# A change to a kernel

A Trainium2 kernel in raw Bass. Each change is traced through the code before it is run; then its result is given, and at the end why.

## The inputs

From the reference program:

~~~python
D_MODEL = 1024
BATCH = 1
SEQ = 1024
DEPTH = 1
N_META = 16
EPS = 1e-6
MLA_HEADS = 8
MLA_NOPE = 64
MLA_ROPE = 32
MLA_V = 64
Q_LORA = 384
KV_LORA = 256
ROPE_BASE = 10000.0
Q_BLOCK = 128
MLA_WIDTH = MLA_HEADS * MLA_V
HG_HEADS = 4
HG_DK = 128
HG_DV = 128
HG_CHUNK = 64
HG_FWIDTH = HG_HEADS * HG_DK
HG_WIDTH = HG_HEADS * HG_DV
N_GROUPS = 8
EXPERTS_PER_GROUP = 8
N_EXPERTS = N_GROUPS * EXPERTS_PER_GROUP
TOP_K = 2
D_EXPERT = 256
MOE_BLOCK = 128
IN_SIZES = (Q_LORA, KV_LORA, MLA_ROPE, HG_FWIDTH, HG_FWIDTH, HG_WIDTH, HG_WIDTH, D_MODEL, D_MODEL)
D_IN = sum(IN_SIZES)
kernel_name = 'hybrid_mla_hgrn2_hiermoe_block'
_drawn_inputs = setup_inputs
def setup_inputs(seed: int = 0) -> dict:
    key = jax.random.key(seed)
    ks = jax.random.split(key, 24)
    f32 = jnp.float32
    def nrm(k, shape, scale):
        return jax.random.normal(k, shape, f32) * scale
    def gain(k, shape):
        return 1.0 + 0.02 * jax.random.normal(k, shape, f32)
    return {
        'x': nrm(ks[0], (BATCH, SEQ, D_MODEL), 1.0),
        'meta_tokens': nrm(ks[1], (N_META, D_MODEL), 1.0),
        'attn_norm': gain(ks[2], (DEPTH, D_MODEL)),
        'w_in': nrm(ks[3], (DEPTH, D_MODEL, D_IN), D_MODEL ** -0.5),
        'q_norm': gain(ks[4], (DEPTH, Q_LORA)),
        'w_uq': nrm(ks[5], (DEPTH, Q_LORA, MLA_HEADS * (MLA_NOPE + MLA_ROPE)), Q_LORA ** -0.5),
        'kv_norm': gain(ks[6], (DEPTH, KV_LORA)),
        'w_ukv': nrm(ks[7], (DEPTH, KV_LORA, MLA_HEADS * (MLA_NOPE + MLA_V)), KV_LORA ** -0.5),
        'lb_table': nrm(ks[8], (DEPTH + 1, HG_FWIDTH), 0.5),
        'hg_norm': gain(ks[9], (DEPTH, HG_WIDTH)),
        'w_br_mla': nrm(ks[10], (DEPTH, MLA_WIDTH, D_MODEL), MLA_WIDTH ** -0.5),
        'w_br_hgrn': nrm(ks[11], (DEPTH, HG_WIDTH, D_MODEL), HG_WIDTH ** -0.5),
        'b_gate': nrm(ks[12], (DEPTH, 2, D_MODEL), 0.02),
        'w_out': nrm(ks[13], (DEPTH, D_MODEL, D_MODEL), D_MODEL ** -0.5),
        'ffn_norm': gain(ks[14], (DEPTH, D_MODEL)),
        'w_group': nrm(ks[15], (DEPTH, D_MODEL, N_GROUPS), D_MODEL ** -0.5),
        'b_group': nrm(ks[16], (DEPTH, N_GROUPS), 0.01),
        'w_route': nrm(ks[17], (DEPTH, D_MODEL, N_EXPERTS), D_MODEL ** -0.5),
        'b_route': nrm(ks[18], (DEPTH, N_EXPERTS), 0.01),
        'w1': nrm(ks[19], (DEPTH, N_EXPERTS, D_MODEL, D_EXPERT), D_MODEL ** -0.5),
        'w3': nrm(ks[20], (DEPTH, N_EXPERTS, D_MODEL, D_EXPERT), D_MODEL ** -0.5),
        'w2': nrm(ks[21], (DEPTH, N_EXPERTS, D_EXPERT, D_MODEL), D_EXPERT ** -0.5),
        'final_norm': gain(ks[22], (D_MODEL,)),
    }
def setup_inputs(seed=0):
    import zlib
    import numpy as np
    out = dict(_drawn_inputs(seed))
    spreads = {}
    factors = {'attn_norm': 3.287,
     'q_norm': 8.0,
     'kv_norm': 8.0,
     'hg_norm': 15.547,
     'b_gate': 6.649,
     'b_group': 36.88,
     'b_route': 39.944,
     'final_norm': 7.975,
     'ffn_norm': 8.0,
     'w_group': 2.729,
     'w_route': 2.915,
     'w1': 2.715}
    for name, (base, spread) in spreads.items():
        noise = np.random.default_rng([zlib.crc32(name.encode()), seed]).standard_normal(out[name].shape)
        drawn = base * np.exp(spread * noise) if base else spread * noise
        out[name] = __import__('jax').numpy.asarray(drawn.astype(out[name].dtype))
    for name, factor in factors.items():
        out[name] = (out[name] * factor).astype(out[name].dtype)
    return out
~~~

## The kernel

This version passes the check below. Parts that the changes do not touch are left out, as marked.

~~~python
from contextlib import ExitStack
import numpy as np
import concourse.bass as bass
from concourse import mybir
F32 = mybir.dt.float32
F32R = mybir.dt.float32r
I32 = mybir.dt.int32
U32 = mybir.dt.uint32
ACT = mybir.ActivationFunctionType
ALU = mybir.AluOpType
AX = mybir.AxisListType
P = 128
D = 1024
DK = D // P
SEQ = 1024
# ... lines 16 to 20 left out
NOPE, VD, HEADS = 64, 64, 8
QH = NOPE + ROPE
# ... lines 23 to 30 left out
C_HG = C_HI + 512
C_GM = C_HG + 512
GROUPS, PER_GROUP, EXPERTS, DE = 8, 8, 64, 256
ROWS = 4
# ... lines 35 to 41 stand in the diff
THIRDS = [(0, 352), (352, 352), (704, NT - 704)]
SWAP = [(i + ROPE // 2) % ROPE for i in range(ROPE)]
class Steps:
    def __init__(self, eng, sem):
        self.eng, self.sem, self.base, self.k = eng, sem, 0, 0
    def mark(self, ins):
        ins.then_inc(self.sem, 1)
        self.k += 1
    def link(self, ins):
        self.mark(ins)
# ... lines 52 to 71 left out
def semaphores(nc, phase):
# ... lines 73 to 77 left out
    def sem(name):
        made.append(nc.alloc_semaphore(name=name))
# ... lines 80 to 84 left out
def settle(eng, g):
    eng.sem_inc(g.settled, 1)
# ... lines 87 to 90 left out
def phase_project(nc, g):
    NCH = SEQ // CH
    NB = 2 * DK
    with ExitStack() as ph:
        sb = lambda n, s, d=F32: ph.enter_context(nc.sbuf_tensor(n, s, d))
# ... lines 96 to 120 left out
        right = lambda n, sh: g.qkv.enter_context(nc.sbuf_tensor(n, sh, F32, side="right"))
# ... lines 122 to 131 left out
        x_in = [sem(f"h_x_in{b}") for b in range(4)]
# ... lines 133 to 161 left out
        bank = lambda i, a=0, n=512, rows=P: g.ps[0:rows, i * 512 + a:i * 512 + a + n]
# ... lines 163 to 198 left out
        def _(sp):
            def load_x(n):
                rows, col = place(ORDER[n])
                if rows == META:
                    sp.dma_start(x[xbuf(n)][0:META, :], g.meta_tokens).then_inc(x_in[xbuf(n)], 16)
                else:
                    sp.dma_start(x[xbuf(n)], g.x[0, col - META:col - META + P, :]).then_inc(x_in[xbuf(n)], 16)
            def load_w(J):
# ... lines 207 to 212 left out
                elif kind in "VK":
                    part = kv_src[:, :, :, NOPE:P] if kind == "V" else kv_src[:, :, :, 0:NOPE]
                    for j in range(2):
                        sp.dma_start(flat[:, j * 512:(j + 1) * 512].rearrange("p (h c) -> p h c", h=HEADS),
                                     part[:, j, :, :]).then_inc(w_in[J % 2], 16)
                else:
                    part = q_src[:, :, :, NOPE:QH] if kind == "R" else q_src[:, :, 4 * r:4 * r + 4, 0:NOPE]
                    size = HEADS * ROPE
                    for j in range(3):
                        sp.dma_start(flat[:, j * size:(j + 1) * size].rearrange("p (h c) -> p h c", h=part.shape[2]),
                                     part[:, j, :, :]).then_inc(w_in[J % 2], 16)
            load_x(0)
            sp.dma_start(gain, g.attn_norm[0:1, :].to_broadcast([P, D])).then_inc(gain_in, 16)
# ... lines 226 to 257 left out
        def _(pool):
            pool.memset(g.ident[:, :], 0.0).then_inc(consts, 1)
# ... lines 260 to 282 left out
        def _(act):
            def sums(n):
                rows, _ = place(ORDER[n])
                act.wait_ge(x_in[xbuf(n)], 16 * (sum(xbuf(m) == xbuf(n) for m in range(n)) + 1))
# ... lines 287 to 291 left out
            def high_u(n):
                rows, col = place(ORDER[n])
                for y in range(2):
                    act.wait_ge(u_tr, 2 * n + y + 1)
                    src = bank(4 + 2 * (n % 2) + y).rearrange("p (j t) -> p j t", j=4)
                    act.activation(g.uTh[:, 4 * y:4 * y + 4, col:col + rows], src[:, :, 0:rows], ACT.Copy).then_inc(uh_ok, 1)
            def split(J):
# ... lines 299 to 301 left out
                act.activation(used(wh, J), used(w, J), ACT.Copy).then_inc(wh_ok, 1)
            def piece(J, n):
# ... lines 304 to 306 left out
                src = bank(p % 3, 0, m)
                act.wait_ge(mm, p + 1)
                if kind == "f":
                    if r:
                        act.wait_ge(b_ok, 3 * r)
                    act.activation(f[:, c:c + m], src, ACT.Sigmoid).then_inc(sig_f, 1)
                elif kind == "i":
                    if r >= 2:
                        act.wait_ge(lo_ok, 2 * (r - 1))
                    act.activation(vt[:, c:c + m], src, ACT.Copy).then_inc(vt_ok, 1)
                elif kind == "q":
                    act.activation(q[:, c:c + m], src, ACT.Sigmoid).then_inc(sig_q, 1)
                elif kind == "g":
                    act.activation(gt[r % 2][:, c:c + m], src, ACT.Sigmoid).then_inc(sig_g, 1)
                elif kind in "ck":
# ... lines 322 to 324 left out
                    act.activation(raw[j][:, c:c + m], src, ACT.Copy).then_inc(raw_ok, 1)
                elif kind == "p":
                    if n == 0:
                        act.wait_ge(m_ok, 4 * HG)
                    act.activation(kpe[0:ROPE, c:c + m], bank(p % 3, 0, m, ROPE), ACT.Copy).then_inc(p_ok, 1)
                elif kind == "s":
                    if r >= 2:
                        act.wait_ge(sg_out[r % 2], 16 * (r // 2))
                    act.activation(sg[r % 2][:, c:c + m], src, ACT.Sigmoid, bias=bias[:, r:r + 1]).then_inc(sg_ok, 1)
                elif kind == "V":
# ... lines 335 to 338 left out
                    act.activation(g.V[0:rows, :, n, :], bank(p % 3, 0, 512, rows).rearrange("p (h c) -> p h c", h=HEADS),
                                   ACT.Copy).then_inc(hv_ok, 1)
                elif kind in "KN":
                    head = 2 * (n // 3) if kind == "K" else 4 * r + 2 * (n // 2)
                    for b in range(2):
                        src = g.ps[NOPE * b:NOPE * (b + 1), (p % 3) * 512:(p % 3) * 512 + m]
# ... lines 345 to 444 left out
        def _(dve):
# ... lines 446 to 455 left out
            def low_u(n):
                rows, col = place(ORDER[n])
                for y in range(2):
                    dve.wait_ge(uh_ok, 2 * n + y + 1)
                    src = bank(4 + 2 * (n % 2) + y).rearrange("p (j t) -> p j t", j=4)
# ... lines 461 to 533 left out
            def squares_n(z):
# ... lines 535 to 537 left out
                for j in NORM_TILES[z]:
# ... lines 539 to 542 left out
                    else:
                        c.link(dve.tensor_tensor(sq_part[:, 0:width], one, one, ALU.mult))
                        ins = dve.tensor_tensor(sq[:, 0:width], sq[:, 0:width], sq_part[:, 0:width], ALU.add)
# ... lines 546 to 549 left out
            def normed_n(z):
# ... lines 551 to 553 left out
                for j in NORM_TILES[z]:
                    one = raw[j][:, 0:width]
                    ins = dve.scalar_tensor_tensor(out=one, in0=one, scalar=lgain[:, j:j + 1], in1=rt[:, 0:width],
# ... lines 557 to 559 left out
            def low_n(z):
                width = NORM_HI[z].shape[2]
                dve.wait_ge(ns_ok, 2)
                for j in NORM_TILES[z]:
                    dve.wait_ge(nh_ok, j + 1)
                    hi, lo = (t[z][:, j - NORM_TILES[z][0], :] for t in (NORM_HI, NORM_LO))
                    ins = dve.tensor_tensor(lo, raw[j][:, 0:width], hi.bitcast(F32), ALU.subtract)
                    if j == NORM_TILES[z][-1]:
                        ins.then_inc(nl_ok, 1)
            def rotated_q(n):
# ... lines 570 to 573 left out
                src = bank(p % 3)
# ... lines 575 to 582 left out
                ins = dve.tensor_tensor(rope_q[r][:, cols], rope_q[r][:, cols], turned_q[:, cols], ALU.add)
# ... lines 584 to 670 left out
        def _(pe):
# ... lines 672 to 750 left out
            def turn(r, t):
                if t == 0:
                    pe.wait_ge(m_ok, 4 * r + 1)
                    pe.wait_ge(kdn_ok, 9 * r + 1)
                else:
                    pe.wait_ge(s_ok, STEPS * r + 4 * (t - 1) + 1)
                pe.transpose(bank(TB, 0, P), kd[:, META + t * P:META + (t + 1) * P], g.ident[:, :]).then_inc(ktr, 1)
# ... lines 758 to 858 left out
def phase_attention(nc, g):
    with ExitStack() as ph:
        sb = lambda n, s, d=F32: ph.enter_context(nc.sbuf_tensor(n, s, d))
# ... lines 862 to 875 left out
        PAIRS, REST = HEADS // 2, 2
        S_BANK, T_BANK, O_BANK, R_BANK = (0, 2), 4, 6, 4
        rows = lambda i: P - META if i == 0 else P
# ... lines 879 to 906 left out
        def _(act):
# ... lines 908 to 938 left out
            for k, (n, i) in enumerate(steps):
# ... lines 940 to 948 left out
                if k == 1:
                    act.wait_ge(ro_mm, 1)
                    act.activation(g.omTh[:, :, SEQ - META:SEQ],
                                   g.ps[:, (O_BANK + 1) * 512:(O_BANK + 1) * 512 + PAIRS * META].rearrange(
                                       "p (n q) -> p n q", q=META), ACT.Copy).then_inc(rh_ok, 1)
# ... lines 954 to 1016 left out
        def _(pe):
# ... lines 1018 to 1026 left out
            def turn(k, b):
                n, i = steps[k]
                pe.wait_ge(nrm_ok[b], k + 1)
                for gi, grp in enumerate(groups(i)):
                    if i >= 4 and b == 1:
                        pe.wait_ge(pa_ok, g_before[k] + gi + 1)
                    for x, t in enumerate(grp):
                        ins = pe.transpose(g.ps[:, (T_BANK + tbank(i, b, gi)) * 512 + x * P:
                                                (T_BANK + tbank(i, b, gi)) * 512 + x * P + rows(i)],
                                           pr[b][0:rows(i), t * P:(t + 1) * P], g.ident[0:rows(i), 0:rows(i)])
                    ins.then_inc(p_tr[b], 1)
# ... lines 1038 to 1106 left out
def phase_merge(nc, g):
    with ExitStack() as ph:
        sb = lambda n, s, d=F32: ph.enter_context(nc.sbuf_tensor(n, s, d))
# ... lines 1110 to 1113 left out
        gate = [sb(f"e_gate{b}", [P, 2, SEQ]) for b in range(2)]
# ... lines 1115 to 1123 left out
        bank = lambda i: g.ps[:, i * 512:(i + 1) * 512]
# ... lines 1125 to 1127 left out
        def _(sp):
            def load_w(n, b):
                for r in range(2):
                    sp.dma_start(w[b][:, r, :, :], br[r][:, :, bass.ds(n * P, P)]).then_inc(w_in[b], 16)
            def load_gates(n, b):
                for r in range(2):
                    sp.dma_start(gate[b][:, r, :], g.gates[bass.ds(n * P + r * D, P), :]).then_inc(gate_in[b], 16)
            def store(n, b):
                sp.wait_ge(m_ok, n + 1)
                sp.dma_start(g.merged[bass.ds(n * P, P), :], m[b][:, :]).then_inc(stored[b], 16)
# ... lines 1138 to 1141 left out
            def turn(n, b):
                sp.wait_ge(wl_ok, n + 1)
                load_w(n + 2, b)
                store(n, b)
                load_gates(n + 2, b)
# ... lines 1147 to 1163 left out
        def _(act):
            def high(n, b, turn):
                wait(act, mm_ok, 4 * (n - 1))
                act.wait_ge(w_in[b], 32 * turn + 32)
                act.activation(wh[b][:, :, :, :], w[b][:, :, :, :], ACT.Copy).then_inc(wh_ok, 1)
            def high_out(n):
                act.wait_ge(wo_in[n % 2], 16 * (n // 2) + 16)
                act.activation(g.woh[:, 2 * n:2 * n + 2, :], wo[n % 2][:, :, :], ACT.Copy).then_inc(woh_ok, 1)
# ... lines 1172 to 1181 left out
        def _(dve):
# ... lines 1183 to 1187 left out
            def merge(n, b, turn, first):
                dve.wait_ge(gate_in[b], 32 * turn + 32)
                if not first:
                    dve.wait_ge(stored[b], 16 * turn)
# ... lines 1192 to 1198 left out
                dve.tensor_tensor(m[b][:, :], m[b][:, :], gate[b][:, 1, :], ALU.add).then_inc(m_ok, 1)
# ... lines 1200 to 1233 left out
def output_part(nc, g, sem):
    with ExitStack() as here:
        m, mh, ml, x = g.m, g.mh, g.ml, g.h_tile
        sb = lambda n, s, d=F32: here.enter_context(nc.sbuf_tensor(n, s, d))
        gain, hT = g.norm_gain, g.hT
        u, junk = sb("f_u", [P, D]), sb("f_junk", [P, 512])
        R = GROUPS + EXPERTS
        FILLS = EXPERTS * SLOTS * ROWS // P // SLOTS
# ... lines 1242 to 1244 left out
                                   sb("f_not8", [P, 8]), sb("f_sel", [P, 8, 8]))
        ex8, sc, warm = sb("f_ex8", [P, 8]), sb("f_sc", [P, 16]), sb("f_warm", [P, 1])
        V = [sb(f"f_V{b}", [P, 2, 3, EXPERTS]) for b in range(2)]
        Ms = [sb(f"f_Ms{b}", [P, EXPERTS]) for b in range(2)]
# ... lines 1249 to 1255 stand in the diff
        m_in = [sem(f"f_m_in{b}") for b in range(2)]
        x_in = [sem(f"f_x_in{b}") for b in range(2)]
        h_out = [sem(f"f_h_out{b}") for b in range(2)]
        u_out = sem("f_u_out")
# ... lines 1260 to 1263 left out
            sem("f_h_tr"), sem("f_hT_ok"), sem("f_lg_mm"), sem("f_lg_ok"), sem("f_eg_ok"), sem("f_d_ok"), sem("f_ed_ok"),
            sem("f_M_ok"), sem("f_ga_ok"), sem("f_Vt_ok"), sem("f_Vg_ok"))
        rk_mm, P_ok, oh_mm, cum_ok, slot_ok, rows_ok, warm_ok, dv, rec_out = (
# ... lines 1267 to 1269 left out
        bank = lambda i, a=0, n=512: g.ps[:, i * 512 + a:i * 512 + a + n]
        m_src = g.merged.rearrange("(j p) t -> p j t", p=P)
        LG = lambda t: bank(6 if t < TT - 1 else 0, 0, R)
        RK, LISTS = bank(6, P, EXPERTS), lambda a, n: bank(7, a, n)
        def sync(sp):
# ... lines 1275 to 1278 left out
            def load_x(t):
                sp.dma_start(x[t % 2][:, :], g.x[0, t * P:(t + 1) * P, :]).then_inc(x_in[t % 2], 16)
# ... lines 1281 to 1283 left out
            def store_u(t):
                sp.wait_ge(u_ok, t + 1)
                sp.dma_start(g.u2[t * P:(t + 1) * P, :], u[:, :]).then_inc(u_out, 16)
# ... lines 1287 to 1294 left out
            sp.dma_start(br[:, GROUPS:R], g.b_route[0:1, :].to_broadcast([P, EXPERTS])).then_inc(cst_in, 16)
            sp.dma_start(gain[:, :], g.ffn_norm[0:1, :].to_broadcast([P, D])).then_inc(cst_in, 16)
# ... lines 1297 to 1327 left out
        def gpsimd(pool):
            pool.memset(fill[:, :], SKIP).then_inc(fill_ok, 1)
            pool.iota(io8[:, :], pattern=[[1, 8]], base=0, channel_multiplier=0,
                      allow_small_or_imprecise_dtypes=True).then_inc(cst, 1)
            pool.iota(io128[:, :, :], pattern=[[0, 2], [1, EXPERTS]], base=0, channel_multiplier=0,
                      allow_small_or_imprecise_dtypes=True).then_inc(cst, 1)
            pool.iota(tok[:, :], pattern=[[P, TT]], base=-int(SKIP), channel_multiplier=1,
# ... lines 1335 to 1339 left out
            pool.wait_ge(rec_z, 1)
            pool.iota(g.rec[:, :, :, 0], pattern=[[2 * P, TT], [1, 2]], base=0, channel_multiplier=2,
                      allow_small_or_imprecise_dtypes=True).then_inc(rec_z, 1)
            pool.iota(g.rec[:, :, :, 2], pattern=[[P, TT], [0, 2]], base=0, channel_multiplier=1,
# ... lines 1344 to 1351 stand in the diff
                settle(pool, g)
                for c in range(2):
                    pool.indirect_dma_start(out=g.table, out_offset=bass.IndirectOffsetOnAxis(ap=g.slot[:, t, c:c + 1], axis=0),
# ... lines 1355 to 1368 stand in the diff
                act.wait_ge(m_in[t % 2], 16 * (t // 2) + 16)
                if t >= 2:
                    act.wait_ge(w_mm, 2 * (t - 2) + 2)
                act.activation(mh[t % 2][:, :, :], m[t % 2][:, :, :], ACT.Copy).then_inc(mh_ok, 1)
# ... lines 1373 to 1376 left out
            def root(t):
                act.wait_ge(ss_ok, 2 * t + 2)
                act.wait_ge(s0_ok, t + 1)
                act.activation(st[:, 3:4], st[:, 1:2], ACT.Sqrt, scale=1.0 / D, bias=st[:, 2:3]).then_inc(rt_ok, 1)
            def turned(t, q):
# ... lines 1382 to 1384 left out
                act.activation(hT[:, 4 * q:4 * q + 4, :], bank(4 + q).rearrange("p (j t) -> p j t", j=4), ACT.Copy).then_inc(hT_ok, 1)
# ... lines 1386 to 1394 left out
            def valued(t):
# ... lines 1396 to 1399 left out
                for k in range(2):
                    act.activation(one[:, k, 0, :], one[:, k, 2, :], ACT.Copy, scale=tok[:, t:t + 1]).then_inc(Vt_ok, 1)
                act.wait_ge(ga_ok, t + 1)
                for k in range(2):
                    act.activation(one[:, k, 1, :], one[:, k, 2, :], ACT.Copy, scale=g.rec[:, t, k, 1:2]).then_inc(Vg_ok, 1)
# ... lines 1405 to 1421 left out
        def vector(dve):
# ... lines 1423 to 1427 left out
            def add(t, q):
                if q == 0:
                    dve.wait_ge(x_in[t % 2], 16 * (t // 2) + 16)
                dve.wait_ge(w_mm, 2 * t + q + 1)
                cols = slice(q * 512, (q + 1) * 512)
                dve.tensor_tensor(x[t % 2][:, cols], x[t % 2][:, cols], bank(2 * (t % 2) + q), ALU.add).then_inc(h_ok, 1)
            def first_sum(t):
# ... lines 1435 to 1437 left out
                dve.tensor_scalar(st[:, 2:3], st[:, 0:1], 1.0 / D, EPS, ALU.mult, ALU.add).then_inc(s0_ok, 1)
# ... lines 1439 to 1445 left out
            def choose(t):
# ... lines 1447 to 1469 left out
                dve.tensor_tensor(Ms[t % 2][:, :], M[:, 0, 2, :], M[:, 1, 2, :], ALU.add).then_inc(M_ok, 1)
# ... lines 1471 to 1480 left out
            def place(t):
                M = V[t % 2]
                dve.wait_ge(rk_mm, t + 1)
                for k in range(2):
                    ins = dve.scalar_tensor_tensor(out=tmp[:, :], in0=M[:, k, 2, :], scalar=1.0, in1=RK, op0=ALU.mult,
# ... lines 1486 to 1492 left out
                dve.tensor_tensor(Mcum[:, :], Mcum[:, :], Ms[t % 2][:, :], ALU.add).then_inc(cum_ok, 1)
            def slots(t):
                dve.scalar_tensor_tensor(out=g.slot[:, t, :], in0=sc[:, 4:6], scalar=float(SLOTS), in1=rank[:, :], op0=ALU.mult,
                                         op1=ALU.add).then_inc(slot_ok, 1)
# ... lines 1497 to 1502 left out
            for t in range(TT):
                add(t, 0)
                first_sum(t)
                add(t, 1)
# ... lines 1507 to 1511 left out
                    low(t + 2)
                choose(t)
                shared(t)
# ... lines 1515 to 1526 stand in the diff
        def tensor(pe):
            def quarter(t, n):
                b, q = t % 2, n // 2
# ... lines 1530 to 1538 left out
            def turn(t, q):
                pe.wait_ge(h_ok, 2 * t + q + 1)
                if t:
                    pe.wait_ge(hT_ok, 2 * (t - 1) + q + 1)
                for j in range(4):
                    last = pe.transpose(bank(4 + q, j * P, P), x[t % 2][:, (4 * q + j) * P:(4 * q + j + 1) * P], g.ident[:, :])
                last.then_inc(h_tr, 1)
# ... lines 1546 to 1573 left out
            for t in range(TT - 1):
# ... lines 1575 to 1584 left out
                if t == TT - 2:
                    turn(t + 1, 0)
                ranks(t)
            turn(TT - 1, 1)
# ... lines 1589 to 1594 left out
            pe.matmul(RK, g.ones[:, :], Mcum[:, :], start=True, stop=True).then_inc(rk_mm, 1)
    return sync, gpsimd, scalar, vector, tensor
def experts_part(nc, g, sem):
    HALF = DE // 2
# ... lines 1599 to 1607 stand in the diff
        y_out = [sem(f"m_y_out{b}") for b in range(XB)]
# ... lines 1609 to 1616 stand in the diff
                                                       sem("v_up_mm"))
        v_sig_ok, v_prod_ok, v_hid_ok, v_h_tr, v_hT_ok = (sem("v_sig_ok"), sem("v_prod_ok"), sem("v_hid_ok"), sem("v_h_tr"),
                                                          sem("v_hT_ok"))
        v_dn_mm, v_y_ok, v_y_out, v_turn, all_out = sem("v_dn_mm"), sem("v_y_ok"), sem("v_y_out"), sem("v_turn"), sem("v_all_out")
        st = sb("z_stat", [P, 2, TT])
        wide = lambda b: g.r13[b][:, :, :, :].rearrange("p r j f -> p (r j f)")
        h = [wide(1 + t // 4)[:, t % 4 * D:t % 4 * D + D] for t in range(TT)]
        gain, square = g.r2[1][:, 0, :], g.r2[1][:, 1, :]
        pair = [wide(3 + t // 2)[:, t % 2 * 2 * D:t % 2 * 2 * D + 2 * D].rearrange("p (c d) -> p c d", c=2) for t in range(TT)]
# ... lines 1626 to 1630 left out
        bank = lambda i, a=0, n=512, r0=0, r1=P: g.ps[r0:r1, i * 512 + a:i * 512 + a + n]
        late_bank = lambda i, a=0, n=512, rows=P: g.ps[0:rows, i * 512 + a:i * 512 + a + n]
        turned = lambda i, n: late_bank(i, 0, n * CAP).rearrange("p (j t) -> p j t", j=n)
        UP_BANK, X_BANK, Y_BANK, H_BANK = 0, 2, 4, 6
# ... lines 1635 to 1649 left out
        def sync(sp):
            for e in range(NBUF, EXPERTS):
                sp.wait_ge(up_mm, e - NBUF + 1)
                g.load_up(sp, e, e % NBUF)
                sp.wait_ge(dn_mm, e - NBUF + 1)
                g.load_down(sp, e, e % NBUF)
            for t in range(TT):
                if t % 4 == 0:
                    sp.wait_ge(up_mm, EXPERTS - NBUF + 1 + t // 4)
                sp.dma_start(h[t], g.h[t * P:(t + 1) * P, :]).then_inc(h_in, 16)
            sp.wait_ge(dn_mm, EXPERTS - NBUF + 1)
            sp.dma_start(gain, g.final_norm[None, :].to_broadcast([P, D])).then_inc(gain_in, 16)
            sp.wait_ge(dn_mm, EXPERTS)
            table = g.table.rearrange("(e b s) r -> e b s r", e=EXPERTS, s=CAP)
            up = [a[0].rearrange("e (p j) f -> p e j f", j=DK) for a in (g.w1, g.w3)]
            down = g.w2[0].rearrange("e (p j) n -> p e j n", j=2)
            def late(k, e, c):
                sp.wait_ge(v_turn, k + 1)
                sp.dma_start(rec[:, :], table[bass.ds(e, 1), bass.ds(c, 1), :, :].rearrange("a b s r -> (a b s) r")
                             ).then_inc(v_rec_in, 16)
                for r in range(2):
                    sp.dma_start(g.r13[0][:, r, :, :], up[r][:, bass.ds(e, 1), :, :].rearrange("p a j f -> p (a j) f")
                                 ).then_inc(v_up_in, 16)
                sp.dma_start(g.r2[0][:, :, :], down[:, bass.ds(e, 1), :, :].rearrange("p a j n -> p (a j) n")
# ... lines 1674 to 1676 left out
            for t in range(TT):
                sp.dma_start(pair[t], y_src[t * P:(t + 1) * P, :, :]).then_inc(pair_in[t], 16)
            for t in range(TT):
                sp.wait_ge(o_ok, t + 1)
# ... lines 1681 to 1708 stand in the diff
                settle(pool, g)
                pool.indirect_dma_start(out=late_x, out_offset=None, in_=g.u2,
                                        in_offset=bass.IndirectOffsetOnAxis(ap=late_rows[:, 2:3], axis=0),
                                        bounds_check=SEQ - 1, oob_is_err=False).then_inc(v_x_in, 16)
                pool.wait_ge(v_y_ok, 2 * k + 2)
                settle(pool, g)
                pool.indirect_dma_start(out=g.y, out_offset=bass.IndirectOffsetOnAxis(ap=late_rows[:, 0:1], axis=0),
                                        in_=late_y, in_offset=None,
                                        bounds_check=2 * SEQ - 1, oob_is_err=False).then_inc(v_y_out, 16)
                pool.wait_ge(v_y_out, 16 * k + 16)
                pool.sem_inc(v_turn, 1)
# ... lines 1720 to 1740 stand in the diff
                for q in range(2):
                    act.wait_ge(v_x_tr, 2 * k + q + 1)
                    act.activation(late_xT[:, 4 * q:4 * q + 4, :], turned(X_BANK + q, 4), ACT.Copy).then_inc(v_xT_ok, 1)
                act.wait_ge(v_up_mm, k + 1)
                act.activation(late_sig[:, :], late_bank(UP_BANK, 0, DE, CAP), ACT.Sigmoid).then_inc(v_sig_ok, 1)
                act.wait_ge(v_h_tr, k + 1)
                act.activation(late_hT[:, :, :], turned(H_BANK, 2), ACT.Copy).then_inc(v_hT_ok, 1)
                for q in range(2):
                    act.wait_ge(v_dn_mm, 2 * k + q + 1)
                    act.activation(late_y[:, q * 512:(q + 1) * 512], late_bank(Y_BANK + q, rows=CAP), ACT.Copy,
                                   scale=rec[:, 1:2]).then_inc(v_y_ok, 1)
            late_blocks(act, late)
            for t in range(TT):
# ... lines 1754 to 1756 left out
                act.activation(st[:, 1, t:t + 1], st[:, 0, t:t + 1], ACT.Sqrt, scale=1.0 / D, bias=g.eps[:, :]).then_inc(rt_ok, 1)
        def vector(dve):
            for e in range(EXPERTS):
                dve.wait_ge(sig_ok, e + 1)
                dve.tensor_tensor(prod[:, :], sig[e % 2][:, :], bank(UP_BANK + e % 2, 0, HALF), ALU.mult).then_inc(prod_ok, 1)
                dve.wait_ge(prod_ok, e + 1)
                dve.tensor_tensor(hid[:, :], prod[:, :], bank(UP_BANK + e % 2, HALF, HALF), ALU.mult).then_inc(hid_ok, 1)
                dve.wait_ge(h_tr, e + 1)
                dve.tensor_copy(hT[:, :, :], bank(H_BANK + e % 2, 0, P).rearrange("p (j t) -> p j t", j=2)).then_inc(hT_ok, 1)
            def late(k, e, c):
# ... lines 1767 to 1769 left out
                dve.tensor_tensor(late_prod[:, :], late_sig[:, :], late_bank(UP_BANK, 0, DE, CAP), ALU.mult).then_inc(v_prod_ok, 1)
                dve.wait_ge(v_prod_ok, k + 1)
                dve.tensor_tensor(late_hid[:, :], late_prod[:, :], late_bank(UP_BANK, DE, DE, CAP), ALU.mult).then_inc(v_hid_ok, 1)
# ... lines 1773 to 1775 left out
            for t in range(TT + 1):
                if t < TT:
                    dve.wait_ge(pair_in[t], 16)
                    dve.tensor_tensor(h[t], h[t], pair[t][:, 0, :], ALU.add).then_inc(first_ok, 1)
                    dve.wait_ge(first_ok, t + 1)
                    dve.tensor_tensor(h[t], h[t], pair[t][:, 1, :], ALU.add).then_inc(sum_ok, 1)
                if t:
                    dve.wait_ge(rt_ok, t)
                    dve.reciprocal(st[:, 1, t - 1:t], st[:, 1, t - 1:t]).then_inc(rc_ok, 1)
                    dve.wait_ge(rc_ok, t)
# ... lines 1786 to 1809 stand in the diff
                    pe.wait_ge(hT_ok, e)
                    if e >= 3:
                        pe.wait_ge(y_ok, 2 * e - 4)
                    for j in range(2):
                        for f in range(2):
# ... lines 1815 to 1821 stand in the diff
            def late(k, e, c):
                pe.wait_ge(v_x_in, 16 * k + 16)
                settle(pe, g)
                for q in range(2):
                    for j in range(4):
                        ins = pe.transpose(late_bank(X_BANK + q, j * CAP, CAP), late_x[:, 4 * q + j::DK], g.ident[0:CAP, 0:CAP])
# ... lines 1828 to 1830 left out
                for j in range(DK):
                    ins = pe.matmul(late_bank(UP_BANK, rows=CAP).rearrange("p (r f) -> p r f", r=2), late_xT[:, j, :],
                                    g.r13[0][:, :, j, :], start=j == 0, stop=j == DK - 1)
                ins.then_inc(v_up_mm, 1)
                pe.wait_ge(v_hid_ok, k + 1)
                settle(pe, g)
                for j in range(2):
                    ins = pe.transpose(late_bank(H_BANK, j * CAP, CAP), late_hid[:, j::2], g.ident[0:CAP, 0:CAP])
# ... lines 1839 to 1848 left out
def phase_experts(nc, g):
    with ExitStack() as ph:
        sem = semaphores(nc, ph)
        g.x_in = [sem(f"x_rows_in{b}") for b in range(XB)]
# ... lines 1853 to 1874 left out
def program(nc, a, out):
# ... lines 1876 to 1879 left out
    g.u2 = nc.dram_tensor("u_moe", [SEQ, D], F32, kind="Internal").ap()
    g.y = nc.dram_tensor("y_moe", [2 * SEQ, D], F32, kind="Internal").ap()
    g.table = nc.dram_tensor("slots", [EXPERTS * SLOTS, ROWS], F32, kind="Internal").ap()
    with ExitStack() as keep:
        g.most = keep.enter_context(nc.sbuf_tensor("most", [P, 1], I32))
        g.ident = keep.enter_context(nc.sbuf_tensor("ident", [P, P], F32))
# ... lines 1886 to 1888 left out
        g.ps = keep.enter_context(nc.psum_tensor("ps", [P, 8 * 512], F32))
        left = lambda st, n, sh, d=F32: st.enter_context(nc.sbuf_tensor(n, sh, d))
# ... lines 1891 to 1894 left out
        g.uTl = g.uT.enter_context(nc.sbuf_tensor("uTl", [P, DK, NT], F32R, side="right"))
        with ExitStack() as g.qkv:
            phase_project(nc, g)
            om = ExitStack()
            g.omTh, g.omTl = left(om, "omTh", [P, 4, SEQ], F32R), left(om, "omTl", [P, 4, SEQ], F32R)
            phase_attention(nc, g)
        wo = ExitStack()
        g.woh = wo.enter_context(nc.sbuf_tensor("woh", [P, DK, D], F32R, side="right"))
        g.wol = wo.enter_context(nc.sbuf_tensor("wol", [P, DK, D], F32R, side="right"))
# ... lines 1904 to 1906 left out
        wraw, late = ExitStack(), ExitStack()
        g.r13 = [left(wraw, f"r13_{b}", [P, 2, DK, DE]) for b in range(AHEAD)]
        g.r2 = [left(wraw, f"r2_{b}", [P, 2, D]) for b in range(AHEAD)]
        wo.close()
        right = lambda n, sh, d=F32: late.enter_context(nc.sbuf_tensor(n, sh, d, side="right"))
        for b in range(AHEAD, AHEAD + 2):
# ... lines 1913 to 1923 stand in the diff
            g.ml = [left(early, f"f_ml{b}", [P, DK, P], F32R) for b in range(2)]
            g.h_tile = [left(early, f"f_x{b}", [P, D]) for b in range(2)]
# ... lines 1926 to 1933 stand in the diff
        phase_experts(nc, g)
        late.close()
        wraw.close()
# ... lines 1937 to 1959 left out
~~~

## The check

Each version is built for the chip and then run in the instruction-level simulator with its race detector on. The run must end, and the outputs must be finite and agree with the reference within bounds. A version can fail by a data race, a semaphore race, a deadlock, NaN or inf, wrong values, a read of memory that it has not written, or a refusal by the build. The simulator fills memory that was never written with NaN and refuses most reads of bytes that still belong to an earlier tile. The race detector takes semaphore waits and drains, with what follows from them, as order. Queue order serves between TensorE's matmuls and transposes, except in the row-tile case below; on another engine it does not order a compute instruction's write after an earlier compute instruction's read, whatever the distance. It also counts as data races, when nothing orders them, two engines on one PSUM bank and 32-partition quadrant, reads included; two matmuls from different row tiles of one tiling mode into one bank and quadrant; and two Pool instructions in which different Q7 cores both read or both write the same 16 partitions, the cores being counted from each operand's start partition. A wait on an engine's compute instruction covers its earlier compute instructions. Most reads of SBUF or PSUM bytes last written under another tensor's name are refused, padding included.

## Change 1, to the kernel above

~~~diff
--- before.py
+++ after.py
@@ -35,7 +35,8 @@
 SLOTS = 1024
 CAP = 64
 NBUF = 7
-XB = 5
+XB = 3
+PAIRS = EXPERTS // 2
 AHEAD = 3
 LEAST = -3.0e38
 SKIP = 4096.0
@@ -1249,7 +1250,7 @@
         Pm = sb("f_Pm", [P, 2, P])
         Mcum, tmp, rank = sb("f_Mcum", [P, EXPERTS]), sb("f_tmp", [P, EXPERTS]), sb("f_rank", [P, 2])
         io8, io128, tok, upper = sb("f_io8", [P, 8]), sb("f_io128", [P, 2, EXPERTS]), sb("f_tok", [P, TT]), sb("f_upper", [P, P])
-        srcf = sb("f_srcf", [P, EXPERTS])
+        srcf = sb("f_srcf", [P, PAIRS])
         fill, xr, xr_in = g.fill, g.xrow, g.x_in
         cst_in, cst, z_ok, rec_z, fill_ok, filled = (sem("f_cst_in"), sem("f_cst"), sem("f_z_ok"), sem("f_rec_z"),
                                                      sem("f_fill_ok"), sem("f_filled"))
@@ -1344,8 +1345,8 @@
                       allow_small_or_imprecise_dtypes=True).then_inc(rec_z, 1)
             pool.wait_ge(rec_z, 3)
             pool.wait_ge(filled, 16 * FILLS)
-            for b in range(AHEAD):
-                pool.memset(xr[b], 0.0).then_inc(z_ok, 1)
+            for i in range(XB - 1):
+                pool.memset(xr[i], 0.0).then_inc(z_ok, 1)
             def record(t):
                 pool.wait_ge(slot_ok, t + 1)
                 pool.wait_ge(ga_ok, t + 1)
@@ -1355,14 +1356,14 @@
                                             in_=g.rec[:, t, c, :], in_offset=None).then_inc(rec_out, 16)
             for t in range(TT - 1):
                 record(t)
-            pool.wait_ge(z_ok, AHEAD)
-            pool.wait_ge(rows_ok, 1)
+            pool.wait_ge(z_ok, XB - 1)
+            pool.wait_ge(rows_ok, 2)
             pool.wait_ge(u_out, 16 * TT)
             settle(pool, g)
-            for e in range(AHEAD):
-                pool.indirect_dma_start(out=xr[e], out_offset=None, in_=g.u2,
-                                        in_offset=bass.IndirectOffsetOnAxis(ap=g.src[0:CAP, e:e + 1], axis=0),
-                                        bounds_check=SEQ - 1, oob_is_err=False).then_inc(xr_in[e], 16)
+            for i in range(XB - 1):
+                pool.indirect_dma_start(out=xr[i], out_offset=None, in_=g.u2,
+                                        in_offset=bass.IndirectOffsetOnAxis(ap=g.src[:, i:i + 1], axis=0),
+                                        bounds_check=SEQ - 1, oob_is_err=False).then_inc(xr_in[i], 16)
             record(TT - 1)
         def scalar(act):
             def split(t):
@@ -1515,12 +1516,16 @@
             place(TT - 1)
             slots(TT - 1)
             dve.wait_ge(oh_mm, TT)
-            dve.tensor_scalar(g.src[:, :], LISTS(0, EXPERTS), SKIP, None, ALU.add).then_inc(rows_ok, 1)
-            c.mark(dve.tensor_scalar(srcf[:, :], LISTS(0, EXPERTS), SKIP, None, ALU.add))
+            halves = [(k, slice(k * CAP, (k + 1) * CAP)) for k in range(2)]
+            for k, part in halves:
+                dve.tensor_scalar(g.src[part, :], LISTS(0, EXPERTS)[part, k::2], SKIP, None, ALU.add).then_inc(rows_ok, 1)
+            for k, part in halves:
+                c.mark(dve.tensor_scalar(srcf[part, :], LISTS(0, EXPERTS)[part, k::2], SKIP, None, ALU.add))
             dve.tensor_copy(g.gate[:, :], LISTS(EXPERTS, EXPERTS)).then_inc(rows_ok, 1)
             dve.wait_ge(dv, c.now())
-            dve.scalar_tensor_tensor(out=g.dst[:, :], in0=srcf[:, :], scalar=2.0, in1=LISTS(2 * EXPERTS, EXPERTS),
-                                     op0=ALU.mult, op1=ALU.add).then_inc(rows_ok, 1)
+            for k, part in halves:
+                dve.scalar_tensor_tensor(out=g.dst[part, :], in0=srcf[part, :], scalar=2.0,
+                                         in1=LISTS(2 * EXPERTS, EXPERTS)[part, k::2], op0=ALU.mult, op1=ALU.add).then_inc(rows_ok, 1)
             dve.wait_ge(rk_mm, TT + 1)
             c.link(dve.tensor_reduce(out=sc[:, 12:13], in_=RK, axis=AX.X, op=ALU.max))
             dve.tensor_copy(g.most[:, :], sc[:, 12:13]).then_inc(g.most_ok, 1)
@@ -1599,9 +1604,10 @@
     LATE = (SLOTS // CAP - 1) * EXPERTS
     with ExitStack() as here:
         sb = lambda n, s, d=F32: here.enter_context(nc.sbuf_tensor(n, s, d))
-        x, y, x_in = g.xrow, g.y_tile, g.x_in
-        xT = [sb(f"m_xT{b}", [P, DK, CAP]) for b in range(2)]
+        x, x_in = g.xrow, g.x_in
+        xT = [sb(f"m_xT{b}", [P, DK, P]) for b in range(2)]
         sig = [sb(f"m_sig{b}", [P, HALF]) for b in range(2)]
+        y = [g.y_first] + [sb(f"m_y{b}", [P, D]) for b in range(1, XB)]
         prod, hid = sb("m_prod", [P, HALF]), sb("m_hid", [P, HALF])
         hT = sb("m_hT", [P, 2, CAP])
         x_zero = sem("m_x_zero")
@@ -1609,8 +1615,9 @@
         x_tr, xT_ok, up_mm, sig_ok, prod_ok, hid_ok = (sem("m_x_tr"), sem("m_xT_ok"), sem("m_up_mm"), sem("m_sig_ok"),
                                                        sem("m_prod_ok"), sem("m_hid_ok"))
         h_tr, hT_ok, dn_mm, y_ok = sem("m_h_tr"), sem("m_hT_ok"), sem("m_dn_mm"), sem("m_y_ok")
-        late_x, late_sig, late_prod, late_hid, late_y = x[0], x[1][:, 0:DE], x[2][:, 0:DE], x[3][:, 0:DE], x[4]
-        late_xT, late_hT = xT[0], hT
+        late_x, late_y = x[0][0:CAP, :], y[0][0:CAP, :]
+        late_sig, late_prod, late_hid = (t[0:CAP, 0:DE] for t in (x[1], x[2], y[1]))
+        late_xT, late_hT = xT[0][:, :, 0:CAP], hT
         rec, late_rows = sb("v_rec", [CAP, ROWS]), sb("v_rows", [CAP, ROWS], I32)
         v_up_in, v_down_in, v_rec_in = sem("v_up_in"), sem("v_down_in"), sem("v_rec_in")
         v_rows_ok, v_x_in, v_x_tr, v_xT_ok, v_up_mm = (sem("v_rows_ok"), sem("v_x_in"), sem("v_x_tr"), sem("v_xT_ok"),
@@ -1681,28 +1688,27 @@
                 sp.dma_start(g.out[0, t * P:(t + 1) * P, :], pair[t][:, 0, :]).then_inc(stored, 16)
             sp.wait_ge(stored, 16 * TT)
         def gpsimd(pool):
-            for b in range(AHEAD, XB):
-                pool.memset(x[b], 0.0).then_inc(x_zero, 1)
-            pool.wait_ge(x_zero, XB - AHEAD)
-            for e in range(EXPERTS + 2):
-                if e + AHEAD < EXPERTS:
-                    b = (e + AHEAD) % XB
-                    if e + AHEAD >= XB:
-                        pool.wait_ge(x_tr, e + AHEAD - XB + 1)
+            pool.memset(x[XB - 1], 0.0).then_inc(x_zero, 1)
+            pool.wait_ge(x_zero, 1)
+            for i in range(PAIRS + 1):
+                n = i + XB - 1
+                if n < PAIRS:
+                    if n >= XB:
+                        pool.wait_ge(x_tr, n - XB + 1)
                     settle(pool, g)
-                    pool.indirect_dma_start(out=x[b], out_offset=None, in_=g.u2,
-                                            in_offset=bass.IndirectOffsetOnAxis(ap=g.src[0:CAP, e + AHEAD:e + AHEAD + 1], axis=0),
-                                            bounds_check=SEQ - 1, oob_is_err=False).then_inc(x_in[b], 16)
-                if e >= 2:
-                    b = (e - 2) % XB
-                    pool.wait_ge(y_ok, 2 * e - 2)
+                    pool.indirect_dma_start(out=x[n % XB], out_offset=None, in_=g.u2,
+                                            in_offset=bass.IndirectOffsetOnAxis(ap=g.src[:, n:n + 1], axis=0),
+                                            bounds_check=SEQ - 1, oob_is_err=False).then_inc(x_in[n % XB], 16)
+                if i >= 1:
+                    n = i - 1
+                    pool.wait_ge(y_ok, 4 * n + 4)
                     settle(pool, g)
-                    pool.indirect_dma_start(out=g.y, out_offset=bass.IndirectOffsetOnAxis(ap=g.dst[0:CAP, e - 2:e - 1], axis=0),
-                                            in_=y[b], in_offset=None,
-                                            bounds_check=2 * SEQ - 1, oob_is_err=False).then_inc(y_out[b], 16)
+                    pool.indirect_dma_start(out=g.y, out_offset=bass.IndirectOffsetOnAxis(ap=g.dst[:, n:n + 1], axis=0),
+                                            in_=y[n % XB][:, :], in_offset=None,
+                                            bounds_check=2 * SEQ - 1, oob_is_err=False).then_inc(y_out[n % XB], 16)
             pool.wait_ge(g.rec_out, 32 * TT)
             for b in range(XB):
-                pool.wait_ge(y_out[b], 16 * len(range(b, EXPERTS, XB)))
+                pool.wait_ge(y_out[b], 16 * len(range(b, PAIRS, XB)))
             pool.sem_inc(v_turn, 1)
             def late(k, e, c):
                 pool.wait_ge(v_rows_ok, k + 1)
@@ -1720,21 +1726,27 @@
             late_blocks(pool, late)
             pool.sem_inc(all_out, 1)
         def scalar(act):
-            for e in range(-1, EXPERTS + 1):
-                if 0 <= e < EXPERTS:
+            def copied(i):
+                act.wait_ge(x_tr, i + 1)
+                if i >= 2:
+                    act.wait_ge(up_mm, 2 * (i - 2) + 2)
+                for q in range(2):
+                    act.activation(xT[i % 2][:, 4 * q:4 * q + 4, :], bank(X_BANK + q).rearrange("p (j t) -> p j t", j=4),
+                                   ACT.Copy).then_inc(xT_ok, 1)
+            copied(0)
+            for e in range(EXPERTS + 1):
+                if e < EXPERTS:
                     act.wait_ge(up_mm, e + 1)
                     act.activation(sig[e % 2][:, :], bank(UP_BANK + e % 2, 0, HALF), ACT.Sigmoid).then_inc(sig_ok, 1)
-                if e + 1 < EXPERTS:
-                    act.wait_ge(x_tr, e + 2)
-                    act.activation(xT[(e + 1) % 2][:, :, :],
-                                   bank(X_BANK + (e + 1) % 2).rearrange("p (j t) -> p j t", j=DK), ACT.Copy).then_inc(xT_ok, 1)
+                if e % 2 == 0 and e // 2 + 1 < PAIRS:
+                    copied(e // 2 + 1)
                 if e >= 1:
-                    b = (e - 1) % XB
-                    if e - 1 >= XB:
-                        act.wait_ge(y_out[b], 16 * ((e - 1) // XB))
+                    i, k = (e - 1) // 2, (e - 1) % 2
+                    if k == 0 and i >= XB:
+                        act.wait_ge(y_out[i % XB], 16 * (i // XB))
                     act.wait_ge(dn_mm, e)
                     for q in range(2):
-                        act.activation(y[b][:, q * 512:(q + 1) * 512],
+                        act.activation(y[i % XB][CAP * k:CAP * (k + 1), q * 512:(q + 1) * 512],
                                        bank(Y_BANK + (e + 1) % 2, 0, 512, CAP * q, CAP * (q + 1)), ACT.Copy,
                                        scale=g.gate[CAP * q:CAP * (q + 1), e - 1:e]).then_inc(y_ok, 1)
             def late(k, e, c):
@@ -1786,24 +1798,28 @@
                     dve.scalar_tensor_tensor(out=pair[t - 1][:, 0, :], in0=h[t - 1], scalar=st[:, 1, t - 1:t],
                                              in1=gain, op0=ALU.mult, op1=ALU.mult).then_inc(o_ok, 1)
         def tensor(pe):
-            for e in range(-1, EXPERTS + 1):
-                if 0 <= e < EXPERTS:
-                    b = e % NBUF
+            def turn(i):
+                pe.wait_ge(x_in[i % XB], 16 * (i // XB) + 16)
+                settle(pe, g)
+                if i:
+                    pe.wait_ge(xT_ok, 2 * i)
+                for j in range(DK):
+                    ins = pe.transpose(bank(X_BANK + j // 4, j % 4 * P, P), x[i % XB][:, j::DK], g.ident[:, :])
+                ins.then_inc(x_tr, 1)
+            turn(0)
+            for e in range(EXPERTS + 1):
+                if e < EXPERTS:
+                    b, i, k = e % NBUF, e // 2, e % 2
                     pe.wait_ge(g.w_up_in[b], 32 * (e // NBUF) + 32)
-                    pe.wait_ge(xT_ok, e + 1)
+                    pe.wait_ge(xT_ok, 2 * i + 2)
                     for j in range(DK):
                         for f in range(2):
                             ins = pe.matmul(bank(UP_BANK + e % 2, 0, DE, CAP * f, CAP * (f + 1)).rearrange("p (r f) -> p r f", r=2),
-                                            xT[e % 2][:, j, :], g.r13[b][:, :, j, HALF * f:HALF * (f + 1)],
+                                            xT[i % 2][:, j, CAP * k:CAP * (k + 1)], g.r13[b][:, :, j, HALF * f:HALF * (f + 1)],
                                             start=j == 0, stop=j == DK - 1)
                     ins.then_inc(up_mm, 1)
-                if e + 1 < EXPERTS:
-                    b = (e + 1) % XB
-                    pe.wait_ge(x_in[b], 16 * ((e + 1) // XB) + 16)
-                    settle(pe, g)
-                    for j in range(DK):
-                        ins = pe.transpose(bank(X_BANK + (e + 1) % 2, j * CAP, CAP), x[b][:, j::DK], g.ident[0:CAP, 0:CAP])
-                    ins.then_inc(x_tr, 1)
+                if e % 2 == 0 and e // 2 + 1 < PAIRS:
+                    turn(e // 2 + 1)
                 if e >= 1:
                     b = (e - 1) % NBUF
                     pe.wait_ge(g.w_down_in[b], 16 * ((e - 1) // NBUF) + 16)
@@ -1815,7 +1831,7 @@
                             ins = pe.matmul(bank(Y_BANK + (e + 1) % 2, 0, 512, CAP * f, CAP * (f + 1)), hT[:, j, :],
                                             g.r2[b][:, j, 512 * f:512 * (f + 1)], start=j == 0, stop=j == 1)
                     ins.then_inc(dn_mm, 1)
-                if 0 <= e < EXPERTS:
+                if e < EXPERTS:
                     pe.wait_ge(hid_ok, e + 1)
                     settle(pe, g)
                     pe.transpose(bank(H_BANK + e % 2, 0, P), hid[:, :], g.ident[:, :]).then_inc(h_tr, 1)
@@ -1913,11 +1929,11 @@
             g.r13.append(right(f"r13_{b}", [P, 2, DK, DE]))
             g.r2.append(right(f"r2_{b}", [P, 2, D]))
         last = right(f"r13_{NBUF - 1}", [P, 2, DK, DE])
-        g.src, g.dst, g.gate = right("src", [P, EXPERTS], I32), right("dst", [P, EXPERTS], I32), right("gate", [P, EXPERTS])
+        g.src, g.dst, g.gate = right("src", [P, PAIRS], I32), right("dst", [P, PAIRS], I32), right("gate", [P, EXPERTS])
         g.rec, g.slot = right("rec", [P, TT, 2, ROWS]), right("slot", [P, TT, 2], I32)
         with ExitStack() as early:
             g.fill = early.enter_context(nc.sbuf_tensor("fill", [P, SLOTS], F32, side="right"))
-        rows = [right(f"rows{b}", [P, D]) for b in range(AHEAD)]
+        g.xrow = [right(f"rows{b}", [P, D])[:, :] for b in range(XB - 1)]
         with ExitStack() as early:
             g.m = [left(early, f"f_m{b}", [P, DK, P]) for b in range(2)]
             g.mh = [left(early, f"f_mh{b}", [P, DK, P], F32R) for b in range(2)]
@@ -1926,8 +1942,8 @@
             g.norm_gain, g.hT = left(early, "f_gain", [P, D]), left(early, "f_hT", [P, DK, P])
         g.r13 += [left(wraw, f"r13_{NBUF - 2}", [P, 2, DK, DE]), last]
         g.r2 += [left(wraw, f"r2_{b}", [P, 2, D]) for b in range(NBUF - 2, NBUF)]
-        rows += [left(wraw, f"rows{b}", [P, D]) for b in range(AHEAD, XB)]
-        g.xrow, g.y_tile = [r[0:CAP, :] for r in rows], [r[CAP:P, :] for r in rows]
+        g.xrow.append(left(wraw, f"rows{XB - 1}", [P, D])[:, :])
+        g.y_first = left(wraw, "m_y0", [P, D])
         g.w_up_in = [keep.enter_context(nc.semaphore(f"w_up_in{b}")) for b in range(NBUF)]
         g.w_down_in = [keep.enter_context(nc.semaphore(f"w_down_in{b}")) for b in range(NBUF)]
         g.load_up, g.load_down = expert_loaders(g)
~~~

### Trace

1. The diff in order.
 - Constants: `XB` 5 to 3, and `PAIRS` = 32.
 - `srcf` shrinks to [P, 32].
 - Pool in the output part: two memsets, two gathers with 128 offsets, `rows_ok` wait of 2.
 - DVE: `g.src`, `srcf` and `g.dst` written in two partition halves with columns `k::2`.
 - Experts allocations: `xT` [P, 8, 128], `y` as three full tiles, late aliases moved.
 - Pool experts: gathers and scatters per pair.
 - ACT: `copied(i)` and y writes at partitions 64k.
 - PE: `turn(i)` into banks 2 and 3, and matmuls on a half of `xT`.
 - Program: `src`/`dst` of 32 columns, `rows0`, `rows1` right, `rows2` and `m_y0` left.

2. Do LISTS rows 64 to 127 hold the same slots as rows 0 to 63? `io128` uses pattern `[[0, 2], [1, EXPERTS]]`, thus 0..63 twice. The old ACT code scaled PSUM partitions 64 to 127 by `g.gate[CAP * q:...]` for the same 64 tokens, which needs that duplication. So `g.src[64+s, i]` is slot s of expert 2i+1, and `g.src[s, i]` is slot s of expert 2i. Shapes are [64, 32] on both sides: columns 0, 2..62 and 1, 3..63. Start partitions 0 and 64 agree between input and output.

3. Does `rows_ok` 2 mean both src halves? The two src writes are the first two increments on DVE, and gate and dst come later. Yes. `srcf` gets two marks, `dve.wait_ge(dv, c.now())` follows both, and `mark` adds one to `k` each time. Empty slots give 4096 for src and at least 8192 for dst, beyond both bounds checks. Scatter destinations for real rows stay distinct, being 2·token + choice.

4. Who writes x before PE reads it? `rows0` and `rows1` are memset, with `z_ok` 2 waited, and `rows2` is memset with `x_zero` 1. Each covers 128 partitions, so rows skipped by the bounds check are zero or an older finite row. `rows0` may lie on `fill`; the wait on `filled` precedes the memset.

5. Left-side aliases. After `early` closes, `r13_5` (16 KiB) and `r2_5`, `r2_6` (16 KiB) take 32 KiB. `rows2` then occupies 32 to 36 KiB, and `m_y0` 36 to 40. The printed early tensors are m, mh, ml, x (8 KiB each), gain and hT (4 KiB each), so `rows2` lies on `f_gain` and `m_y0` on `f_hT`. Is gain still read when Pool clears `rows2`? Pool has waited `u_out` 16·8, and the stores follow `u_ok`, which follows the gain product. The first write of `m_y0` is ACT after `dn_mm` 1, a later PE instruction than the logit matmuls reading hT. Both are ordered.

6. The two parts' own tensors share a base too, because `here` closes on return. `xT[0]` covers `f_u`, whose stores are complete through `u_out`. `xT[1]` covers 4 to 8 KiB and `sig[0]` 8 to 8.5 KiB of that region. Could ACT's `copied(1)` hit what DVE still uses after `rows_ok` 2, namely `srcf` or `sc`? `srcf` has at least 6144 + 32 + 64 + 3072 + 512 + 1024 and more before it, over 12 KiB, so it falls under `m_y1` or later. ACT writes y only after `dn_mm` 1, which needs `hT_ok` 1 from DVE, behind the whole tail. `sc` lies behind lines 1242 to 1244, which are left out. If they hold the router weights (8·72·4 = 2304 bytes) with `br` and the logits, `sc` is past 9216 and is covered the same way; without them it could sit under `xT[1]`. The deciding lines are unseen; this stays a residual risk.

7. Space, near the limit, in bytes: seven r13 and r2 172032; three rows and three y 24576; xT 8192; sig 1024; prod and hid 1024; hT 512; src, dst, gate 512; rec and slot 320; ident 512, most 4; stat and late rows 96. The sum is 208804. A likely `ones` tile adds 512. The Trainium skill's SBUF page leaves about 208 KiB, 212992, so some 3.6 KiB remains for small unseen items. The output part shrank by more than 4 KiB.

8. PSUM. `turn(i)` fills banks 2 and 3, four 128-column transposes each. It waits `xT_ok` 2i: turn(1) 2, turn(16) 32, turn(31) 62, that is both copies of pair i-1. At the handoff, bank 3 was last read by `add(7, 1)`, long before the gather. Bank 6 (RK) is rewritten only after `hid_ok` 1, behind DVE's reduce. Each up matmul covers all 128 rows in two column tiles as before.

9. `xT` reuse: `copied(i)` waits `up_mm` 2i-2, so for i=2 experts 0 and 1 are done, and for i=31 experts 0 to 61. Expert e waits `xT_ok` 2i+2: 2 at e=0 and 1, 4 at e=2, 64 at e=63.

10. Deadlock run. PE turn(0), up 0, turn(1) (`xT_ok` 2), then `hid_ok` 1; ACT copied(0), sig 0, copied(1). At e=2 PE needs `xT_ok` 4, already given at ACT's e=0; turn(2) needs the gather of Pool trip 0. Pool trip 1 waits `x_tr` 1, gathers pair 3 into x[0], then waits `y_ok` 4, reached at ACT's e=2. turn(3) at e=4 needs that gather, already issued. In the middle, the gather of pair n follows the wait for scatter n-4, met by e=2n-6, before turn(n) at e=2n-2. Last: scatter 31 waits `y_ok` 128, the full 64·2. No cycle.

11. y reuse: at i=3 ACT waits `y_out[0]` 16, and k=1 follows the same wait. All four [64, 512] quarters are written before a scatter reads, so nothing unwritten is read. Final waits are 11, 11 and 10 scatters times 16, matching 32 pairs.

12. Late aliases: x[0], x[1], x[2], y[0], y[1] are free once `v_turn` follows all `y_out` waits, which imply the transposes. `late_xT` is a [P, 8, 64] view with shapes unchanged, and every late tile starts at partition 0 as before.

13. The riskiest new access is ACT's write of `xT[1]` over output-part scratch, closed for `srcf` by its offset and by `hT_ok`, and only probably for `sc`. Space is second. All printed counts agree, so the forecast is a pass.

Verdict before the run: it passes the check (chance of passing: 75 in 100).

### Result

The version passed the check. It also gave the right result on a Trainium2 chip.

## Why change 1 passed

A near version failed with a data race:

~~~text
RaceCondition: Single-core race (core 0)
WRITE(f_u) without proper synchronization with prior op WRITE(f_hT) which is Activation instruction #523, but this WRITE is only synchronized with Activation instructions through #522.
Prior Instruction I-8744 : ACT Activation wait:S[f_h_tr]>=1 out=[dt.float32@f_hT_set:[[1024, 128], [1, 512]]] in=[dt.float32@ps_set+2048:[[4096, 128], [1, 512]], 0, 1, 0] func=ActivationFunctionType.Copy  update:S[f_hT_ok]++1
[cut]
~~~

From that version to this one:

~~~diff
--- before.py
+++ after.py
@@ -1608,5 +1608,5 @@
         xT = [sb(f"m_xT{b}", [P, DK, P]) for b in range(2)]
         sig = [sb(f"m_sig{b}", [P, HALF]) for b in range(2)]
-        y = [sb(f"m_y{b}", [P, D]) for b in range(XB)]
+        y = [g.y_first] + [sb(f"m_y{b}", [P, D]) for b in range(1, XB)]
         prod, hid = sb("m_prod", [P, HALF]), sb("m_hid", [P, HALF])
         hT = sb("m_hT", [P, 2, CAP])
@@ -1944,4 +1944,5 @@
         g.r2 += [left(wraw, f"r2_{b}", [P, 2, D]) for b in range(NBUF - 2, NBUF)]
         g.xrow.append(left(wraw, f"rows{XB - 1}", [P, D])[:, :])
+        g.y_first = left(wraw, "m_y0", [P, D])
         g.w_up_in = [keep.enter_context(nc.semaphore(f"w_up_in{b}")) for b in range(NBUF)]
         g.w_down_in = [keep.enter_context(nc.semaphore(f"w_down_in{b}")) for b in range(NBUF)]
~~~

The easiest place to break was the left allocation stack. `early` closes while the output part still uses `g.hT`, so the output part's own tensors must start above its bytes. The printed early tensors total 40 KiB, with `f_hT` at 36 to 40. The left tensors that follow take 16 (`r13_5`) + 16 (`r2_5`, `r2_6`) + 4 (`rows2`) = 36 KiB. The old `XB` of 5 left two rows there, reaching 40; now `g.xrow.append(left(wraw, f"rows{XB - 1}", [P, D])[:, :])` adds only one. `g.y_first = left(wraw, "m_y0", [P, D])` supplies the missing 4 KiB, so `f_u`, the first tensor of `sb` in `output_part`, begins past `f_hT`.

The near version built all of `y` inside the experts part. Its `f_u` therefore fell on `f_hT`, and the message names exactly that: a write of `f_u` synchronised with Activation only through #522, while I-8744, #523, writes `f_hT`. The writer of `f_u` is cut, likely the DVE step that forms u. The rule, from the code and the message: tensors with different names on the same bytes need their own ordering. `m_y0` itself is first written by ACT after `dn_mm` 1, behind the last reads of `f_hT`.

The trace in hindsight. The forecast was right. Step 5 carried the deciding sum, `rows2` to 36 KiB and `m_y0` to 40, but did not draw from it that `f_u` is thereby kept off `f_hT`; step 13 looked for the main risk in `xT[1]` instead. Step 9 is false in "for i=31 experts 0 to 61": `up_mm` 2·31 - 2 = 60 covers experts 0 to 59, enough, since `xT[1]` last served experts 58 and 59. The other counts, 208804 bytes included, recount correctly. Step 6 left `sc` open on left-out lines, and step 7 guessed at `ones` and small unseen items; the passing build and run settle both doubts for this version. Step 3's "2·token + choice" also rests on left-out lines.

To carry over. When a change moves buffers off a stack whose lower bytes are still used through a handle from a closed scope, add up where the next scope's first tensor now starts, and check that every live old tensor lies below it or is ordered with it.
